# A change to a kernel

A Trainium2 kernel in raw Bass. Each change is traced through the code before it is run; then its result is given, and at the end why.

## The inputs

From the reference program:

~~~python
D_MODEL = 1024
BATCH = 1
SEQ = 256
DEPTH = 2
DEC_BATCH = 8
DEC_SEQ = 4
PAST_LEN = 2048
PAGE_SIZE = 128
N_EVEN = (DEPTH + 1) // 2
N_ODD = DEPTH // 2
RET_HEADS = 4
RET_DK = 128
RET_DV = 128
RET_WIDTH = RET_HEADS * RET_DK
RET_CHUNK = 128
ROPE_BASE = 10000.0
CONV_DIM = D_MODEL // 2
CONV_WIDTH = 3
AB_IN = 4 * RET_WIDTH + 3 * CONV_DIM
AB_OUT = RET_HEADS * RET_DV + CONV_DIM
HG_HEADS = 8
HG_DK = D_MODEL // HG_HEADS
HG_DV = D_MODEL // HG_HEADS
HG_DIM = HG_HEADS * HG_DK
HG_CHUNK = 64
PEER_HEADS = 8
PEER_DK = 256
N_KEYS = 128
N_EXPERTS = N_KEYS * N_KEYS
PEER_TOPK = 16
PEER_BLOCK = 128
NORM_EPS = 1e-6
kernel_name = 'retconv_hgrn2_peer_adaln_step'
_drawn_inputs = setup_inputs
def setup_inputs(seed: int = 0) -> dict:
    key = jax.random.key(seed)
    ks = jax.random.split(key, 24)
    D = D_MODEL
    def nrm(k, shape, s):
        return jax.random.normal(k, shape, jnp.float32) * s
    return {
        'x_prompt': nrm(ks[0], (BATCH, SEQ, D), 1.0),
        'x_sample': nrm(ks[1], (DEC_BATCH, DEC_SEQ, D), 1.0),
        'state_ret': nrm(ks[2], (N_EVEN, DEC_BATCH, RET_HEADS, RET_DK, RET_DV), 0.5),
        'state_conv': nrm(ks[3], (N_EVEN, DEC_BATCH, CONV_WIDTH - 1, CONV_DIM), 1.0),
        'state_hgrn': nrm(ks[4], (N_ODD, DEC_BATCH, HG_HEADS, HG_DK, HG_DV), 0.5),
        'c_prompt': nrm(ks[5], (BATCH, D), 1.0),
        'c_sample': nrm(ks[6], (DEC_BATCH, D), 1.0),
        'ada_w': nrm(ks[7], (DEPTH, D, 6 * D), 0.5 * D ** -0.5),
        'ada_b': nrm(ks[8], (DEPTH, 6 * D), 0.02),
        'norm_mix_g': 1.0 + nrm(ks[9], (DEPTH, D), 0.02),
        'norm_ffn_g': 1.0 + nrm(ks[10], (DEPTH, D), 0.02),
        'ab_w_in': nrm(ks[11], (N_EVEN, D, AB_IN), D ** -0.5),
        'ret_norm_g': 1.0 + nrm(ks[12], (N_EVEN, RET_HEADS, RET_DV), 0.02),
        'conv_w': nrm(ks[13], (N_EVEN, CONV_WIDTH, CONV_DIM), CONV_WIDTH ** -0.5),
        'ab_w_out': nrm(ks[14], (N_EVEN, AB_OUT, D), AB_OUT ** -0.5),
        'hg_w_in': nrm(ks[15], (N_ODD, D, 4 * HG_DIM), D ** -0.5),
        'hg_lower_bounds': nrm(ks[16], (DEPTH, HG_DIM), 0.1),
        'hg_norm_g': 1.0 + nrm(ks[17], (N_ODD, HG_HEADS, HG_DV), 0.02),
        'hg_w_out': nrm(ks[18], (N_ODD, HG_DIM, D), HG_DIM ** -0.5),
        'peer_wq': nrm(ks[19], (DEPTH, D, PEER_HEADS * PEER_DK), D ** -0.5),
        'peer_keys': nrm(ks[20], (DEPTH, PEER_HEADS, 2, N_KEYS, PEER_DK // 2), (PEER_DK // 2) ** -0.5),
        'peer_u': nrm(ks[21], (DEPTH, N_EXPERTS, D), D ** -0.5),
        'peer_v': nrm(ks[22], (DEPTH, N_EXPERTS, D), 0.5),
        'final_norm_g': 1.0 + nrm(ks[23], (D,), 0.02),
    }
def setup_inputs(seed=0):
    import zlib
    import numpy as np
    out = dict(_drawn_inputs(seed))
    spreads = {}
    factors = {'norm_ffn_g': 3.199, 'ret_norm_g': 7.177, 'hg_norm_g': 8.0, 'final_norm_g': 2.904}
    for name, (base, spread) in spreads.items():
        noise = np.random.default_rng([zlib.crc32(name.encode()), seed]).standard_normal(out[name].shape)
        drawn = base * np.exp(spread * noise) if base else spread * noise
        out[name] = __import__('jax').numpy.asarray(drawn.astype(out[name].dtype))
    for name, factor in factors.items():
        out[name] = (out[name] * factor).astype(out[name].dtype)
    return out
~~~

## The kernel

This version passes the check below. Parts that the changes do not touch are left out, as marked.

~~~python
from contextlib import ExitStack
import numpy as np
import concourse.bass as bass
from concourse import mybir
F32 = mybir.dt.float32
F32R = mybir.dt.float32r
U32 = mybir.dt.uint32
ALU = mybir.AluOpType
ACT = mybir.ActivationFunctionType
AX = mybir.AxisListType
P = 128
D_MODEL = 1024
KC = D_MODEL // P
T_PROMPT = 256
N_SEQ, L_SEQ = 8, 4
T_SAMPLE = N_SEQ * L_SEQ
T = T_PROMPT + T_SAMPLE
PAST_LEN = 2048
LAYERS = 2
RET_HEADS = 4
HG_HEADS = 8
# ... lines 22 to 27 left out
NS = N_SEQ + 2
# ... lines 29 to 32 left out
RING = 4
HALF = D_MODEL // 2
ADA, AB_IN, OUT, WQ, EXP, HG_IN = 48, 28, 8, 16, 128, 32
ROWS = 512
SECTIONS = [("ada0a", 16), ("ab_in", AB_IN), ("ada0b", 32), ("ab_out", OUT), ("wq0", WQ), ("u0", EXP), ("ada1", ADA),
            ("v0", EXP), ("hg_in", HG_IN), ("hg_out", OUT), ("wq1", WQ), ("u1", EXP), ("v1", EXP)]
COUNT = dict(SECTIONS)
FIRST, SPLIT, LINEAR = {}, {}, {}
_n = _b = _m = 0
for _name, _count in SECTIONS:
    FIRST[_name], SPLIT[_name], LINEAR[_name] = _n, _b, _m
# ... lines 44 to 48 left out
LOG_GAMMA = np.log(1.0 - 2.0 ** (-5.0 - np.arange(RET_HEADS)))
# ... lines 50 to 65 left out
def trunk(nc, t):
    with ExitStack() as ctx:
# ... lines 68 to 71 left out
        big = sb("big", [P, N_KEYS * T])
        hs = sb("hs", [P, 2, KC, T], F32R)
        raw = sb("raw", [P, RING, D_MODEL])
        spl = sb("spl", [P, 2, 2, D_MODEL], F32R)
        mod = sb("mod", [P, ADA, NS])
        cs = sb("cs", [P, KC, NS])
        choice = sb("choice", [P, 3, T])
        onehot = sb("onehot", [P, 8, P])
        ident = sb("ident", [P, P])
        ones = sb("ones", [P, P])
        iota = sb("iota", [P, P])
        rstd = sb("rstd", [P, T])
# ... lines 84 to 90 stand in the diff
        apart, seconds = (hs[:].rearrange("p a b c -> p (a b c)")[:, 8 * P * w:8 * P * w + 8 * P].rearrange("p (s j e) -> p s j e", s=2, j=4)
                          for w in range(2))
        ret_gain = small[:, 32:36]
        hg_gain = small[:, 36:44]
# ... lines 95 to 118 left out
        q_decay = r0.take(RET_HEADS, T)
        att_decay = r0.take(RET_HEADS, P)
        att_decay_s = r0.take(RET_HEADS, T_SAMPLE)
        key_decay = r0.take(3, RET_HEADS)
        seq_mask = r0.take(N_SEQ)
        roped = r0.take(2 * RET_HEADS, T)
        swapped = r0.take(2 * RET_HEADS, T)
        qd = r0.take(RET_HEADS, T)
        vtok = r0.take(3, RET_HEADS, P)
        ktok = r0.take(3, RET_HEADS, P)
        att = r0.take(3, RET_HEADS, P)
        ret_s1 = r0.take(RET_HEADS, P)
        ret_s2 = r0.take(RET_HEADS, P)
        ret_state = r0.take(N_SEQ, RET_HEADS, P)
# ... lines 133 to 138 left out
        proj1 = r1.take(HG_IN, T)
        logf = r1.take(HG_HEADS, T)
# ... lines 141 to 177 left out
        ada_b = sb("ada_b", [P, LAYERS, ADA])
# ... lines 179 to 182 left out
        raw_landed = [sem(f"raw_landed{s}") for s in range(RING)]
# ... lines 184 to 186 left out
        chain, act_chain = sem("chain"), sem("act_chain")
        c_silu = sem("c_silu")
        ada_full = sem("ada_full")
        ada_row, ada_turned, ada_read = sem("ada_row"), sem("ada_turned"), sem("ada_read")
# ... lines 191 to 197 left out
        sqo_ready, varo_ready, stdo_ready = sem("sqo_ready"), sem("varo_ready"), sem("stdo_ready")
# ... lines 199 to 211 left out
        o_full, o_out = sem("o_full"), sem("o_out")
# ... lines 213 to 217 left out
        def section(eng, name, step, first=False, groups=None):
            n = COUNT[name] // RING
            lo, hi = groups or (0, n)
            if first:
                for s in range(RING):
# ... lines 223 to 225 left out
            if end > lo:
                with eng.Fori(lo, end) as i:
                    for s in range(RING):
                        step(i, s)
            if hi == n:
                for s in range(RING):
# ... lines 232 to 235 left out
        def after(name, i, s, ahead=1):
            if isinstance(i, int) and 4 * i + s + ahead >= COUNT[name]:
                nxt = FOLLOWED.get(name)
                return (SPLIT[nxt], FIRST[nxt] // 4) if nxt and 4 * i + s + ahead == COUNT[name] else None
            return i * 4 + (SPLIT[name] + s + ahead), i + (FIRST[name] // 4 + (s + ahead) // 4)
        @block.sync
        def _(sp):
            def load(name, src, before=None, groups_before=0):
# ... lines 244 to 254 stand in the diff
                section(sp, name, step, first=True)
            load("ada0a", t["ada_w"][0][0:16])
            load("ab_in", t["ab_w_in"], "ada0a", 4)
            load("ada0b", t["ada_w"][0][16:48], "ab_in", 4)
            load("ab_out", t["ab_w_out"], "ada0b", 12)
            load("wq0", t["peer_wq"][0], "ab_out")
            load("u0", t["peer_u"][0], "wq0")
            load("ada1", t["ada_w"][1], "u0", 12)
            load("v0", t["peer_v"][0], "ada1", 24)
# ... lines 264 to 269 left out
        def _(pool):
            for dst, src in ((ident[:], t["ident"]), (ones[:], t["ones"]), (iota[:], t["iota"]),
                             (ada_b[:], t["ada_b"]), (norm_g[:], t["norm_g"]), (small[:, 32:64], t["gains"]),
                             (cs[:], t["c"])):
# ... lines 274 to 280 left out
            def peer(l):
# ... lines 282 to 287 left out
                with pool.Fori(0, T // TOKENS) as i:
                    for g in range(TOKENS // 4):
                        n = i * (TOKENS // 4) + (T // 4 * l + g)
                        pool.wait_ge(second_ready, n + 1)
                        pool.tensor_tensor(apart[:, g % 2], iota[:, None, :].broadcast_to([P, 4, P]),
                                           choice[:, 1, bass.ds(i * TOKENS + 4 * g, 4)][:, :, None].broadcast_to([P, 4, P]),
# ... lines 294 to 306 left out
            def load_state(head, slot):
                pool.dma_start(s_in[:, slot:slot + 1], t["state_hgrn"][:, bass.ds(of_head(head, 1, 0), 1)]).then_inc(s_landed[slot], 16)
            def store_state(head, slot):
                pool.wait_ge(s_updated, of_head(head, 1, 1))
                pool.dma_start(t["hg_s"][:, bass.ds(of_head(head, 1, 0), 1)], s_out[:, slot:slot + 1]).then_inc(s_stored[slot], 16)
            for j in range(2):
                load_state((0, j), j)
            with pool.Fori(0, HG_HEADS // 2 - 1) as pair:
# ... lines 315 to 318 left out
            for j in range(2):
                store_state((HG_HEADS // 2 - 1, j), j)
            for j in range(2):
                pool.wait_ge(s_stored[j], 16 * (HG_HEADS // 2))
# ... lines 323 to 331 left out
        def _(act):
            def high_half(number, group, slot, part):
                act.wait_ge(raw_landed[slot], (group + 1) * 16)
                if not (isinstance(number, int) and number < 2):
                    act.wait_ge(half_done, number * 2 + (part - 3))
                cols = slice(HALF * part, HALF * part + HALF)
                act.activation(spl[:, slot % 2, 0, cols], raw[:, slot, cols], ACT.Copy).then_inc(high_ready, 1)
            def high(number, group, slot):
                high_half(number, group, slot, 0)
                high_half(number, group, slot, 1)
# ... lines 342 to 345 left out
            def read_out(name, reader, groups, first=False):
                if groups[0] == 0:
                    split_high(name, 0, 0)
                    split_high(name, 0, 0, ahead=2, parts=(0,))
                def step(i, s):
                    act.wait_ge(half_done, i * 8 + 2 * (SPLIT[name] + s + 1))
                    reader(i, s)
# ... lines 353 to 372 stand in the diff
                read_out(name, reader, groups, first)
            def only_split(name):
                section(act, name, lambda i, s: split_high(name, i, s))
            def norm(j):
# ... lines 377 to 382 left out
                act.activation(rstd[:], rstd[:], ACT.Sqrt).then_inc(std_ready, 1)
            def high_input(k):
                act.wait_ge(h_ready, k)
                act.activation(hs[:, 0, :, :], h, ACT.Copy).then_inc(h_high, 1)
            def peer(l):
# ... lines 388 to 390 left out
                copy_out(f"wq{l}", query, ACT.Copy, (0, WQ // 4))
                act.wait_ge(x_spilled, 16 * (l + 1))
                def expert_in(i, s):
                    act.activation(gates[:, bass.ds(i * 4 + s, 1), :], ps[:, s % 2:s % 2 + 1, 0:T], ACT.Gelu).then_inc(gelu_ready, 1)
                read_out(f"u{l}", expert_in, groups=(0, topk_row // 4))
                act.wait_ge(topk_done, l + 1)
                act.activation(rstd[:], rstd[:], ACT.Exp).then_inc(exped, 1)
                read_out(f"u{l}", expert_in, groups=(topk_row // 4, EXP // 4))
                if l == 0:
                    act.sem_inc(second_ready, 2)
                with act.Fori(0, T // TOKENS) as i:
                    for g in range(TOKENS // 4):
# ... lines 403 to 405 left out
                        act.wait_ge(apart_squared, n + 1)
                        act.wait_ge(onehot_free, i * TOKENS + (T * l + 4 * g + 4))
# ... lines 408 to 416 stand in the diff
                    act.activation(hs[:, 0, bass.ds(slot, 1), :], gates[:, bass.ds(e, 1), :], ACT.Copy).then_inc(w_high, 1)
                act.wait_ge(w_ready, (T // 4) * (l + 1))
                weight_high(0, 0)
                def expert_out(i, s):
                    split_high(f"v{l}", i, s)
                    if not (isinstance(i, int) and 4 * i + s == EXP - 1):
                        act.wait_ge(half_done, i * 8 + 2 * (SPLIT[f"v{l}"] + s))
                        weight_high(i * 4 + (s + 1), (s + 1) % 2)
# ... lines 425 to 445 stand in the diff
            norm(2)
            high_input(4)
            copy_out("hg_in", proj1, ACT.Silu, (0, 2))
            copy_out("hg_in", proj1, ACT.Sigmoid, (2, 4))
            copy_out("hg_in", proj1, ACT.Copy, (4, 6))
            copy_out("hg_in", proj1, ACT.Silu, (6, 8))
# ... lines 452 to 454 left out
            act.activation(logf, proj1[:, 8:16, :], ACT.Ln).then_inc(log_ready, 1)
            act.wait_ge(gates_ready, 1)
            def stage_head(head, slot):
                for k in range(3):
                    act.activation(stage[:, slot, k:k + 1, :], proj1[:, bass.ds(of_head(head, 1, 8 * k), 1), :], ACT.Copy).then_inc(staged, 1)
# ... lines 460 to 463 left out
            def tokens_out(head):
                for k, dst in enumerate((h_vtok, h_ktok)):
                    act.wait_ge(tok_full, of_head(head, 2, k + 1))
                    act.activation(dst[:, 0:2, :], ps[:, 6 + k, 0:2 * P].rearrange("p (c v) -> p c v", v=P), ACT.Copy)
                    act.activation(dst[0:32, 2, :], ps[0:32, 6 + k, 2 * P:3 * P], ACT.Copy).then_inc(tok_out, 1)
            def output_out(head):
                act.wait_ge(o_full, of_head(head, 1, 1))
                act.activation(h[:, bass.ds(of_head(head, 1, 0), 1), :], ps[:, 0:1, 0:T], ACT.Copy).then_inc(o_out, 1)
# ... lines 472 to 474 left out
            with act.Fori(0, HG_HEADS // 2 - 1) as pair:
# ... lines 476 to 480 left out
            last_pair = HG_HEADS // 2 - 1
# ... lines 482 to 484 left out
            tokens_out((last_pair, 1))
            output_out((last_pair, 1))
# ... lines 487 to 494 stand in the diff
            norm(4)
        @block.vector
        def _(dve):
            chained, taken = Tally(), Tally()
            def link(ins):
                chained.count()
                ins.then_inc(chain, 1)
                dve.wait_ge(chain, chained.at())
            def product():
# ... lines 504 to 506 left out
                return ps[:, bank, :]
            def released():
                dve.wait_ge(glue_free, taken.at())
            def low(number, slot):
                for part in range(2):
                    dve.wait_ge(high_ready, number * 2 + (part + 1))
                    cols = slice(HALF * part, HALF * part + HALF)
                    dve.tensor_tensor(spl[:, slot % 2, 1, cols], raw[:, slot, cols],
# ... lines 515 to 518 left out
            def only_split(name, first=False, groups=None):
                section(dve, name, lambda i, s: split_low(name, i, s), first=first, groups=groups)
            def mean_root(j):
                s = product()
                dve.tensor_scalar(rstd[:], s[:, 0:T], 1.0 / D_MODEL, None, ALU.mult).then_inc(glue_free, 1)
                released()
                dve.tensor_scalar(rstd[:], rstd[:], EPS, None, ALU.add).then_inc(var_ready, 1)
                dve.wait_ge(std_ready, j + 1)
                link(dve.reciprocal(rstd[:], rstd[:]))
            def norm(j):
                l, part = j // 2, 24 * (j % 2)
                gain = norm_g[:, j, :, None].broadcast_to([P, KC, NS])
                link(dve.tensor_scalar(amp[:], mod[:, part + 8:part + 16, :], 1.0, None, ALU.add))
                link(dve.tensor_tensor(amp[:], amp[:], gain, ALU.mult))
                mean_root(j)
                link(dve.tensor_tensor(h, x, rstd[:, None, :].broadcast_to([P, KC, T]), ALU.mult))
                hs_view = h[:, :, T_PROMPT:T].rearrange("p k (s j) -> p k s j", j=L_SEQ)
                for k in range(KC):
                    dve.tensor_scalar(h[:, k, 0:T_PROMPT], h[:, k, 0:T_PROMPT], amp[:, k, 0:1], mod[:, part + k, 0:1],
                                      ALU.mult, ALU.add)
                    per_seq = amp[:, k, 1:9, None].broadcast_to([P, N_SEQ, L_SEQ])
                    ins = dve.tensor_tensor(hs_view[:, k], hs_view[:, k], per_seq, ALU.mult)
                link(ins)
                for k in range(KC):
                    per_seq = mod[:, part + k, 1:9, None].broadcast_to([P, N_SEQ, L_SEQ])
# ... lines 544 to 548 left out
            def add_to_x(k, k_static, bank, gate, freed, freed_value):
                xk = x[:, k, :] if k_static else x[:, bass.ds(k, 1), :]
                xk = xk if k_static else xk.rearrange("p a t -> p (a t)")
                if k_static:
                    gp, gsq = gate[:, k, 0:1], gate[:, k, 1:9]
# ... lines 554 to 558 left out
                dve.tensor_tensor(samp_tmp, bank[:, T_PROMPT:T].rearrange("p (s j) -> p s j", j=L_SEQ),
                                  gsq[:, :, None].broadcast_to([P, N_SEQ, L_SEQ]), ALU.mult).then_inc(freed, 1)
# ... lines 561 to 563 left out
            def project_out(name, gate):
# ... lines 565 to 572 left out
                dve.sem_inc(x_ready, 1)
            def retention():
# ... lines 575 to 581 left out
                dve.tensor_tensor(roped, roped, swapped, ALU.add).then_inc(roped_ready, 1)
                dve.wait_ge(roped_ready, 1)
                dve.tensor_tensor(qd, roped[:, 0:4, :], q_decay, ALU.mult).then_inc(qd_ready, 1)
# ... lines 585 to 587 left out
                released()
                dve.tensor_tensor(ret_vmask[:, :, :], vtok[0:32, 2, 0:1, :].broadcast_to([T_SAMPLE, N_SEQ, P]),
                                  seq_mask[0:32, :, None].broadcast_to([T_SAMPLE, N_SEQ, P]), ALU.mult).then_inc(vmask_ready, 1)
                for c, (_, n) in enumerate(TILES):
                    s = product()
                    dve.tensor_tensor(ktok[0:n, c, :, :], s[0:n, :].rearrange("p (h v) -> p h v", v=P),
                                      key_decay[0:n, c, :, None].broadcast_to([n, RET_HEADS, P]), ALU.mult).then_inc(glue_free, 1)
                for c, (_, n) in enumerate(TILES):
                    s = product()
                    mask = att_decay if n == P else att_decay_s[0:n]
                    dve.tensor_tensor(att[0:n, c, :, 0:n], s[0:n, 0:RET_HEADS * n].rearrange("p (h i) -> p h i", i=n),
# ... lines 599 to 601 left out
                released()
                s = product()
                for hd in range(RET_HEADS):
# ... lines 605 to 607 left out
                for hd in range(RET_HEADS):
                    s = product()
                    dve.tensor_copy(h[:, hd, :], s[:, 0:T]).then_inc(glue_free, 1)
                for hd in range(RET_HEADS):
# ... lines 612 to 616 left out
                    if hd + 1 < RET_HEADS:
                        dve.tensor_tensor(ret_vmask[:, :, :], vtok[0:32, 2, hd + 1:hd + 2, :].broadcast_to([T_SAMPLE, N_SEQ, P]),
                                          seq_mask[0:32, :, None].broadcast_to([T_SAMPLE, N_SEQ, P]), ALU.mult).then_inc(vmask_ready, 1)
                released()
# ... lines 621 to 642 left out
                                                       in1=b, op0=ALU.mult, op1=ALU.add)
                    link(ins)
# ... lines 645 to 661 stand in the diff
                dve.wait_ge(hg_tables, 16 * 5)
                dve.wait_ge(lin_free, LINEAR["hg_out"])
                link(dve.tensor_tensor(lbt, bounds[:, 0, :], bounds[:, 1, :], ALU.max))
                dve.tensor_tensor(bounds, bounds, lbt[:, None, :].broadcast_to([P, 2, HG_HEADS]), ALU.subtract).then_inc(bound_in, 1)
                dve.wait_ge(bound_out, 1)
                link(dve.tensor_tensor(lbt, bounds[:, 0, :], bounds[:, 1, :], ALU.add))
                link(dve.reciprocal(lbt, lbt))
                link(dve.tensor_tensor(lb, bounds[:, 1, :], lbt, ALU.mult))
                link(dve.tensor_scalar(one_lb, lb, -1.0, 1.0, ALU.mult, ALU.add))
                for hd in range(HG_HEADS):
                    f = proj1[:, 8 + hd, :]
# ... lines 673 to 675 left out
                dve.tensor_scalar(proj1[:, 8:16, :], proj1[:, 8:16, :], -1.0, 1.0, ALU.mult, ALU.add).then_inc(gates_ready, 1)
                def halves(v, m):
                    n = T_PROMPT if m > 2 else T
                    w = v[:, 0:n].rearrange("p (n m) -> p n m", m=2 * m)
                    return w[:, :, 0:m], w[:, :, m:2 * m], w[:, :, m - 1:m].broadcast_to([P, n // (2 * m), m])
                def distances(head, slot):
                    b = fac[:, slot, 8, :]
                    link(dve.tensor_tensor_scan(b, restart, logf[:, bass.ds(of_head(head, 1, 0), 1), :].rearrange("p a t -> p (a t)"), 0.0, ALU.mult, ALU.add))
# ... lines 684 to 688 left out
                    for lo, hi, m in ((0, T_PROMPT, P), (T_PROMPT, T, L_SEQ)):
                        bb = b[:, lo:hi].rearrange("p (n m) -> p n m", m=m)
                        dd = fac[:, slot, 7, lo:hi].rearrange("p (n m) -> p n m", m=m)
                        ins = dve.tensor_tensor(dd, bb[:, :, m - 1:m].broadcast_to([P, (hi - lo) // m, m]), bb, ALU.subtract)
# ... lines 693 to 704 left out
                def scores(head, slot):
                    dve.wait_ge(tok_out, of_head(head, 2, 1))
                    dve.tensor_tensor(h_vmask[0:32], h_vtok[0:32, 2:3, :].broadcast_to([T_SAMPLE, N_SEQ, P]),
                                      h_seq_mask[0:32, :, None].broadcast_to([T_SAMPLE, N_SEQ, P]), ALU.mult).then_inc(h_vm_ready, 1)
# ... lines 709 to 718 left out
                    dve.scalar_tensor_tensor(out=h_out[:, bass.ds(of_head(head, 1, 0), 1), :].rearrange("p a v -> p (a v)"), in0=h_s1,
                                             scalar=fac[:, slot, 8, T_PROMPT - 1:T_PROMPT], in1=s[:, P:2 * P], op0=ALU.mult, op1=ALU.add).then_inc(glue_free, 1)
                def update_states(head, slot):
# ... lines 722 to 729 left out
                    released()
                    dve.sem_inc(s_updated, 1)
# ... lines 732 to 734 left out
                with dve.Fori(0, HG_HEADS // 2 - 1) as pair:
# ... lines 736 to 742 left out
                chained.leave(HG_HEADS // 2 - 1)
                taken.leave(HG_HEADS // 2 - 1)
                last_pair = HG_HEADS // 2 - 1
                scores((last_pair, 0), 0)
                decayed((last_pair, 1), 1)
                update_states((last_pair, 0), 0)
# ... lines 749 to 754 stand in the diff
                    split_low(f"u{l}", fed[0] // 4, fed[0] % 4)
                    fed[0] += 1
# ... lines 757 to 762 left out
                released()
                for c in range(3):
                    lists = (LISTS, LISTS, 4)[c]
                    heads = lists // 2
# ... lines 767 to 791 left out
                    best, pos = best_of[c], pos_u[:, 0:heads * TOPK].rearrange("p (h k) -> p h k", k=TOPK)
                    for hd in range(heads):
                        ins = dve.tensor_tensor(comb[:, hd, :].rearrange("p (a b) -> p a b", b=TOPK),
                                                tv[:, hd, 0, :, None].broadcast_to([P, TOPK, TOPK]),
                                                tv[:, hd, 1:2, :].broadcast_to([P, TOPK, TOPK]), ALU.add)
# ... lines 797 to 799 left out
                    for hd in range(heads):
# ... lines 801 to 804 left out
                    for hd in range(heads):
# ... lines 806 to 810 left out
                    for hd in range(heads):
# ... lines 812 to 840 left out
                dve.sem_inc(topk_done, 1)
# ... lines 842 to 845 left out
            def gate_picks(l):
                dve.wait_ge(exped, l + 1)
                for c in range(3):
                    heads = (8, 8, 2)[c]
# ... lines 850 to 854 left out
                for c in range(3):
                    heads = (8, 8, 2)[c]
# ... lines 857 to 859 left out
            def turn_picks(l):
# ... lines 861 to 868 left out
                dve.sem_inc(choice_ready, 1)
            def weigh(l):
                if l == 0:
                    dve.sem_inc(gate_free, 2)
# ... lines 873 to 878 left out
                def apply(i, g):
                    dve.wait_ge(onehot_free, i * TOKENS + (T * l + 4 * g + 4 + 8))
                    w = gates[:, :, bass.ds(i * TOKENS + 4 * g, 4)]
                    dve.tensor_tensor(w, w, ps[:, 6 + g % 2, :].rearrange("p (j e) -> p e j", j=4), ALU.mult).then_inc(gate_free, 1)
# ... lines 883 to 889 left out
                dve.sem_inc(w_ready, T // 4)
            def peer(l):
# ... lines 892 to 895 left out
                dve.tensor_copy(amp[:], mod[:, 40:48, :])
                group = topk(l)
                middle = topk_row // 4 + 1
                only_split(f"u{l}", groups=(group, middle))
                gate_picks(l)
                only_split(f"u{l}", groups=(middle, EXP // 4))
# ... lines 902 to 906 left out
                def weight_low(e, slot):
                    dve.tensor_tensor(hs[:, 1, slot, :], gates[:, bass.ds(e, 1), :].rearrange("p a t -> p (a t)"),
# ... lines 909 to 911 left out
                def expert_out(i, s):
                    split_low(f"v{l}", i, s)
                    if not (isinstance(i, int) and 4 * i + s == EXP - 1):
# ... lines 915 to 919 left out
                for k in range(KC):
                    chained.count()
                    ins = add_to_x(k, True, ps[:, k, :], amp, chain, chained.at())
                    link(ins)
                dve.sem_inc(x_ready, 1)
            dve.wait_ge(ada_read, 2 * 4)
# ... lines 926 to 931 left out
            head_norm(RET_HEADS, roped[:, 0:RET_HEADS, :], proj0[:, 12:16, :], ret_gain, 1)
            low_input(2)
            dve.wait_ge(ada_read, 2 * 12)
            project_out("ab_out", 16)
            peer(0)
            dve.wait_ge(ada_read, 2 * 24)
            norm(2)
# ... lines 939 to 945 stand in the diff
            mean_root(4)
            link(dve.tensor_tensor(h, x, rstd[:, None, :].broadcast_to([P, KC, T]), ALU.mult))
            dve.tensor_tensor(h, h, final_gain[:, :, None].broadcast_to([P, KC, T]), ALU.mult).then_inc(y_ready, 1)
        @block.tensor
        def _(pe):
            made = Tally()
            def bank():
# ... lines 953 to 956 left out
                return ps[:, n, :]
# ... lines 958 to 961 left out
            def linear(name, src, first=False, read=lin_free, read_before=None, groups=None):
                m0 = LINEAR[name] if read_before is None else read_before
                def step(i, s):
                    if not (isinstance(i, int) and 4 * i + m0 + s < 2):
                        pe.wait_ge(read, i * 4 + (m0 + s - 1))
                    for k in range(KC):
                        if k % 4 == 0:
                            pe.wait_ge(low_ready, i * 8 + (2 * (SPLIT[name] + s) + k // 4 + 1))
                        ins = three(ps[:, s % 2, 0:T], s % 2, slice(k * P, k * P + P), src[:, 0, k, :], src[:, 1, k, :],
                                    k == 0, k == KC - 1)
# ... lines 972 to 997 stand in the diff
                for k in range(KC):
                    ins = pe.matmul(s[:, 0:T], ones[:], src[:, k, :], start=k == 0, stop=k == KC - 1)
                ins.then_inc(glue_full, 1)
            def head_squares(heads, src, k):
                pe.wait_ge(sqo_ready, k)
                for hd in range(heads):
                    s = bank()
                    pe.matmul(s[:, 0:T], ones[:], src[:, hd, :], start=True, stop=True).then_inc(glue_full, 1)
            def retention():
                pe.wait_ge(ret_tables, 16 * 10)
                pe.wait_ge(lin_free, LINEAR["ab_out"])
                for c in range(2 * RET_HEADS):
                    s = bank()
                    pe.matmul(s[:, 0:T], swap, proj0[:, c, :], start=True, stop=True).then_inc(glue_full, 1)
                for t0, n in TILES:
                    s = bank()
# ... lines 1014 to 1021 stand in the diff
                    for hd in range(RET_HEADS):
                        ins = pe.transpose(s[0:n, hd * P:hd * P + P], roped[:, 4 + hd, t0:t0 + n], ident[:])
                    ins.then_inc(glue_full, 1)
                for t0, n in TILES:
                    s = bank()
# ... lines 1027 to 1040 stand in the diff
                    s = bank()
                    for c in range(2):
                        pe.matmul(s[:, c * P:c * P + P], vtok[:, c, hd, :], att[:, c, hd, :], start=True, stop=c == 0, skip_group_check=True)
                    pe.matmul(s[:, P:2 * P], ret_s1[:, hd, :], qd[:, hd, P:2 * P], start=False, stop=True, skip_group_check=True)
                    pe.matmul(s[:, T_PROMPT:T], vtok[0:32, 2, hd, :], att[0:32, 2, hd, 0:32], start=True, stop=False, skip_group_check=True)
                    for q in range(N_SEQ):
                        lo = T_PROMPT + L_SEQ * q
# ... lines 1048 to 1061 stand in the diff
                    for c, (t0, n) in enumerate(TILES):
                        ins = pe.transpose(ps[0:n, 6, c * P:c * P + P], stage[:, slot, 2, t0:t0 + n], ident[:])
                    ins.then_inc(tok_full, 1)
                    pe.wait_ge(x_lev_ready, of_head(head, 1, 1))
                    for c, (t0, n) in enumerate(TILES):
                        ins = pe.transpose(ps[0:n, 7, c * P:c * P + P], fac[:, slot, 7, t0:t0 + n], ident[:])
# ... lines 1068 to 1088 left out
                    o = ps[:, 0, :]
# ... lines 1090 to 1105 left out
                    pe.wait_ge(o_out, of_head(head, 1, 1))
                with pe.Fori(0, HG_HEADS // 2) as pair:
# ... lines 1108 to 1110 left out
                made.leave(HG_HEADS // 2)
            def peer(l):
# ... lines 1113 to 1130 left out
                linear(f"u{l}", hs, first=l == 0, read=gelu_ready, read_before=EXP * l, groups=(0, middle))
                pe.wait_ge(picks_ready, l + 1)
                for c in range(2):
                    s = bank()
                    for q in range(3):
                        ins = pe.transpose(s[:, q * P:q * P + P], pick_of[c][:, q, :], ident[:])
                    ins.then_inc(glue_full, 1)
                linear(f"u{l}", hs, read=gelu_ready, read_before=EXP * l, groups=(middle, EXP // 4))
                pe.wait_ge(gelu_ready, EXP * (l + 1))
                pe.wait_ge(choice_ready, l + 1)
                if l == 0:
# ... lines 1142 to 1148 stand in the diff
                            pe.wait_ge(first_ready, i * TOKENS + (T * l + 4 * g + j + 1))
                            if j == 0:
                                pe.wait_ge(second_ready, i * (TOKENS // 4) + (T // 4 * l + g + 1 + 2))
                            pe.matmul(ps[:, 6 + g % 2, j * P:j * P + P], onehot[:, (4 * g + j) % 8, :], seconds[:, g % 2, j, :].bitcast(F32),
                                      start=True, stop=True).then_inc(onehot_free, 1)
                        if l == 0 and g in (1, 3):
                            turn(i + 12, g // 2)
                pe.wait_ge(w_ready, (T // 4) * (l + 1))
                pe.wait_ge(glue_free, made.at())
                if l == 0:
                    pe.wait_ge(ada_read, 2 * 24)
                def expert_out(i, s):
                    e = 4 * i + s if isinstance(i, int) else None
                    pe.wait_ge(w_low, i * 4 + (EXP * l + s + 1))
                    for k in range(KC):
                        if k % 4 == 0:
                            pe.wait_ge(low_ready, i * 8 + (2 * (SPLIT[f"v{l}"] + s) + k // 4 + 1))
                        ins = three(ps[:, k, 0:T], s % 2, slice(k * P, k * P + P), hs[:, 0, s % 2, :], hs[:, 1, s % 2, :],
# ... lines 1167 to 1169 left out
                section(pe, f"v{l}", expert_out, first=True)
                pe.wait_ge(x_ready, 2 * l + 2)
# ... lines 1172 to 1178 stand in the diff
            linear("ab_in", hs, first=True)
            retention()
            head_squares(RET_HEADS, swapped, 2)
            pe.wait_ge(h_low, 2)
            pe.wait_ge(ada_read, 2 * 12)
# ... lines 1184 to 1189 left out
            head_squares(HG_HEADS, logf, 4)
# ... lines 1191 to 1194 left out
def tables():
# ... lines 1196 to 1205 left out
    q_decay = np.broadcast_to(np.exp(lg[:, None] * (in_chunk + 1.0))[None], (P, RET_HEADS, T)).astype(f)
# ... lines 1207 to 1210 left out
    key = np.zeros((P, 3, RET_HEADS))
# ... lines 1212 to 1214 left out
    restart = np.broadcast_to((in_chunk != 0).astype(f), (P, T)).copy()
# ... lines 1216 to 1219 left out
    return {
        "ident": np.eye(P, dtype=f), "ones": np.ones((P, P), f), "iota": np.broadcast_to(np.arange(P, dtype=f), (P, P)).copy(),
# ... lines 1222 to 1226 left out
def kernel(x_prompt, x_sample, state_ret, state_conv, state_hgrn, c_prompt, c_sample,
           ada_w, ada_b, norm_mix_g, norm_ffn_g, ab_w_in, ret_norm_g, conv_w, ab_w_out,
# ... lines 1229 to 1251 left out
    ins = {
        "x": xt.T.reshape(KC, P, T).transpose(1, 0, 2),
        "c": c.T.reshape(KC, P, NS).transpose(1, 0, 2),
        "state_ret": np.asarray(state_ret)[0].transpose(2, 0, 1, 3),
        "state_conv": np.asarray(state_conv)[0].reshape(N_SEQ, 2, 4, P).transpose(3, 2, 0, 1),
        "state_hgrn": np.asarray(state_hgrn)[0].transpose(2, 1, 0, 3),
# ... lines 1258 to 1287 left out
~~~

## The check

Each version is built for the chip and then run in the instruction-level simulator with its race detector on. The run must end, and the outputs must be finite and agree with the reference within bounds. A version can fail by a data race, a semaphore race, a deadlock, NaN or inf, wrong values, a read of memory that it has not written, or a refusal by the build. The simulator fills memory that was never written with NaN and refuses most reads of bytes that still belong to an earlier tile.

## Change 1, to the kernel above

~~~diff
--- before.py
+++ after.py
@@ -84,7 +84,8 @@
         small = sb("small", [P, 96])
         ps = ctx.enter_context(nc.psum_tensor("ps", [P, 8, 512], F32))
         onehot_flat = onehot[:].rearrange("p a b -> p (a b)")
-        cond_rows = rstd[0:NS, 0:ROWS // 2]
+        cond_rows = [onehot_flat[0:NS, ROWS * j:ROWS * j + ROWS] for j in range(2)]
+        half_rows = rstd[0:NS, 0:ROWS // 2]
         best_of = [rstd[:, P * c:P * c + w].rearrange("p (h k) -> p h k", k=TOPK) for c, w in enumerate((P, P, 32))]
         pick_of = [onehot_flat[:, 3 * P * c:3 * P * c + 3 * w].rearrange("p (q i) -> p q i", q=3) for c, w in enumerate((P, P, 32))]
         samp_tmp = small[:, 0:32].rearrange("p (s j) -> p s j", j=L_SEQ)
@@ -244,11 +245,11 @@
                 def step(i, s):
                     if isinstance(i, int) and i == 0:
                         if before is not None and before.startswith("ada"):
-                            sp.wait_ge(ada_full, groups_before)
+                            sp.wait_ge(ada_full, 4 * groups_before + s - 3)
                         elif before is not None:
                             sp.wait_ge(low_ready, 2 * (SPLIT[before] + COUNT[before] + s - 3))
                     elif name.startswith("ada"):
-                        sp.wait_ge(ada_full, i + groups_before)
+                        sp.wait_ge(ada_full, i * 4 + (4 * groups_before + s - 3))
                     else:
                         sp.wait_ge(low_ready, i * 8 + 2 * (SPLIT[name] + s - 3))
                     sp.dma_start(raw[:, s, :], src[i * 4 + s]).then_inc(raw_landed[s], 16)
@@ -353,20 +354,31 @@
                     split_high(name, i, s, ahead=2, parts=(1,))
                     split_high(name, i, s, ahead=3, parts=(0,))
                 section(act, name, step, first=first, groups=groups)
-            def cond_row(g, r):
-                act.wait_ge(ada_full, g + 1)
-                act.activation(cond_rows, ps[0:NS, 0, 256 * r:256 * r + 256], ACT.Copy).then_inc(ada_row, 1)
-            def cond_column(g, r, layer, chunk):
+            def cond_row(g):
+                act.wait_ge(ada_full, 4 * g + 4)
+                act.activation(cond_rows[g % 2], ps[0:NS, 6 + g % 2, :], ACT.Copy).then_inc(ada_row, 2)
+            def cond_column(g):
+                act.wait_ge(ada_turned, 2 * g + 2)
+                for q in range(4):
+                    c = 4 * g + q
+                    ins = act.activation(mod[:, c, :], ps[:, g % 2, NS * q:NS * q + NS], ACT.Identity, bias=ada_b[:, 0, c:c + 1])
+                ins.then_inc(ada_read, 2)
+            def conditioning(groups):
+                for g in groups:
+                    cond_row(g)
+                    if g > groups[0]:
+                        cond_column(g - 1)
+                cond_column(groups[-1])
+            def next_row(g, r):
+                act.wait_ge(ada_full, g * 4 + 4)
+                act.activation(half_rows, ps[0:NS, 0, 256 * r:256 * r + 256], ACT.Copy).then_inc(ada_row, 1)
+            def next_column(g, r, chunk):
                 act.wait_ge(ada_turned, g * 2 + (r + 1))
                 for q in range(2):
                     c = chunk + (2 * r + q)
                     ins = act.activation(mod[:, bass.ds(c, 1), :].rearrange("p a n -> p (a n)"), ps[:, 1, NS * q:NS * q + NS],
-                                         ACT.Identity, bias=ada_b[:, layer, bass.ds(c, 1)])
+                                         ACT.Identity, bias=ada_b[:, 1, bass.ds(c, 1)])
                 ins.then_inc(ada_read, 1)
-            def conditioning(g):
-                for r in range(2):
-                    cond_row(g, r)
-                    cond_column(g, r, 0, 4 * g)
             def copy_out(name, dst, func, groups, first=False):
                 def reader(i, s):
                     act.activation(dst[:, bass.ds(i * 4 + s, 1), :], ps[:, s % 2:s % 2 + 1, 0:T], func).then_inc(lin_free, 1)
@@ -408,9 +420,9 @@
                         act.activation(seconds[:, g % 2], apart[:, g % 2].bitcast(F32), ACT.Relu, bias=1.0, scale=-1.0).then_inc(second_ready, 1)
                         if l == 0:
                             if g in (2, 4):
-                                cond_column(i + 12, g // 2 - 1, 1, i * 4)
+                                next_column(i + 12, g // 2 - 1, i * 4)
                             if g in (0, 2):
-                                cond_row(i + 12, g // 2)
+                                next_row(i + 12, g // 2)
                 if l == 0:
                     high(SPLIT["v0"], FIRST["v0"] // 4, 0)
                 def weight_high(e, slot):
@@ -425,21 +437,20 @@
                 section(act, f"v{l}", expert_out)
             act.wait_ge(const_landed, 16 * 7)
             act.activation(cs[:], cs[:], ACT.Silu).then_inc(c_silu, 1)
-            for g in range(4):
-                conditioning(g)
+            conditioning(range(4))
             high(0, FIRST["ab_in"] // 4, 0)
             norm(0)
             high_input(1)
             copy_out("ab_in", proj0, ACT.Copy, (0, 3), first=True)
             copy_out("ab_in", proj0, ACT.Silu, (3, 4))
             copy_out("ab_in", proj0, ACT.Copy, (4, 7))
-            for g in range(4, 12):
-                conditioning(g)
+            conditioning(range(4, 12))
             high(SPLIT["ab_out"], FIRST["ab_out"] // 4, 0)
             act.wait_ge(sqo_ready, 1)
             act.activation(swapped[:, 0:RET_HEADS, :], h[:, 0:RET_HEADS, :], ACT.Square).then_inc(sqo_ready, 1)
-            act.wait_ge(varo_ready, 1)
-            act.activation(roped[:, 0:RET_HEADS, :], roped[:, 0:RET_HEADS, :], ACT.Sqrt).then_inc(stdo_ready, 1)
+            for hd in range(RET_HEADS):
+                act.wait_ge(varo_ready, hd + 1)
+                act.activation(roped[:, hd, :], roped[:, hd, :], ACT.Sqrt).then_inc(stdo_ready, 1)
             high_input(2)
             only_split("ab_out")
             peer(0)
@@ -487,8 +498,9 @@
             act.wait_ge(o_out, HG_HEADS)
             act.wait_ge(sqo_ready, 3)
             act.activation(logf, h, ACT.Square).then_inc(sqo_ready, 1)
-            act.wait_ge(varo_ready, 2)
-            act.activation(proj1[:, 8:16, :], proj1[:, 8:16, :], ACT.Sqrt).then_inc(stdo_ready, 1)
+            for hd in range(HG_HEADS):
+                act.wait_ge(varo_ready, RET_HEADS + hd + 1)
+                act.activation(proj1[:, 8 + hd, :], proj1[:, 8 + hd, :], ACT.Sqrt).then_inc(stdo_ready, 1)
             high_input(5)
             only_split("hg_out")
             peer(1)
@@ -645,17 +657,18 @@
                 link(dve.tensor_tensor(h[:, 4:8, :], h[:, 4:8, :], proj0[:, 16:20, :], ALU.mult))
             def head_norm(heads, mean, gate, gain, k):
                 dve.sem_inc(sqo_ready, 1)
+                link(dve.tensor_tensor(gate, gate, gain[:, :, None].broadcast_to([P, heads, T]), ALU.mult))
+                link(dve.tensor_tensor(gate, gate, h[:, 0:heads, :], ALU.mult))
                 for hd in range(heads):
                     s = product()
                     dve.tensor_scalar(mean[:, hd, :], s[:, 0:T], 1.0 / P, EPS, ALU.mult, ALU.add).then_inc(glue_free, 1)
-                released()
-                dve.sem_inc(varo_ready, 1)
-                dve.wait_ge(stdo_ready, k)
-                link(dve.reciprocal(mean, mean))
-                o = h[:, 0:heads, :]
-                link(dve.tensor_tensor(o, o, mean, ALU.mult))
-                link(dve.tensor_tensor(o, o, gate, ALU.mult))
-                link(dve.tensor_tensor(o, o, gain[:, :, None].broadcast_to([P, heads, T]), ALU.mult))
+                    released()
+                    dve.sem_inc(varo_ready, 1)
+                for hd in range(heads):
+                    dve.wait_ge(stdo_ready, k + hd)
+                    link(dve.reciprocal(mean[:, hd, :], mean[:, hd, :]))
+                    ins = dve.tensor_tensor(h[:, hd, :], gate[:, hd, :], mean[:, hd, :], ALU.mult)
+                link(ins)
                 dve.sem_inc(mixer_done, 1)
                 dve.sem_inc(h_ready, 1)
             def hgrn():
@@ -749,6 +762,7 @@
                 scores((last_pair, 1), 1)
                 update_states((last_pair, 1), 1)
                 dve.sem_inc(state_ready, 1)
+                dve.wait_ge(o_out, HG_HEADS)
             def topk(l):
                 fed = [0]
                 def feed():
@@ -939,7 +953,7 @@
             low_input(4)
             only_split("hg_in")
             hgrn()
-            head_norm(HG_HEADS, proj1[:, 8:16, :], proj1[:, 24:32, :], hg_gain, 2)
+            head_norm(HG_HEADS, proj1[:, 8:16, :], proj1[:, 24:32, :], hg_gain, RET_HEADS + 1)
             low_input(5)
             project_out("hg_out", 16)
             peer(1)
@@ -972,26 +986,33 @@
                         if k % 4 == 3:
                             ins.then_inc(half_done, 1)
                 section(pe, name, step, first=first, groups=groups)
-            def condition(g, group):
-                for s in range(RING):
-                    pe.wait_ge(raw_landed[s], (group + 1) * 16)
-                if not (isinstance(g, int) and g == 0):
-                    pe.wait_ge(ada_row, g * 2)
+            def condition(out, group):
                 for k in range(KC):
-                    ins = pe.matmul(ps[0:NS, 0, :], cs[:, k, :], raw[:, k // 2, ROWS * (k % 2):ROWS * (k % 2) + ROWS],
+                    if k % 2 == 0:
+                        pe.wait_ge(raw_landed[k // 2], (group + 1) * 16)
+                    ins = pe.matmul(out, cs[:, k, :], raw[:, k // 2, ROWS * (k % 2):ROWS * (k % 2) + ROWS],
                                     start=k == 0, stop=k == KC - 1)
-                ins.then_inc(ada_full, 1)
+                    if k % 2:
+                        ins.then_inc(ada_full, 1)
+            def condition_first(g, start=False):
+                if g > 1:
+                    pe.wait_ge(ada_row, 2 * (g - 1))
+                condition(ps[0:NS, 6 + g % 2, :], (FIRST["ada0a"] // 4 + g) if g < 4 else (FIRST["ada0b"] // 4 + g - 4))
+                if not start:
+                    turn_first(g - 1)
+            def turn_first(g):
+                pe.wait_ge(ada_row, 2 * (g + 1))
+                if g > 1:
+                    pe.wait_ge(ada_read, 2 * (g - 1))
+                for q in range(4):
+                    ins = pe.matmul(ps[:, g % 2, NS * q:NS * q + NS], cond_rows[g % 2][:, P * q:P * q + P], ident[0:NS, 0:NS], start=True, stop=True)
+                ins.then_inc(ada_turned, 2)
             def turn(g, r):
                 pe.wait_ge(ada_row, g * 2 + (r + 1))
-                if not (isinstance(g, int) and g == 0 and r == 0):
-                    pe.wait_ge(ada_read, g * 2 + r)
+                pe.wait_ge(ada_read, g * 2 + r)
                 for q in range(2):
-                    ins = pe.matmul(ps[:, 1, NS * q:NS * q + NS], cond_rows[:, P * q:P * q + P], ident[0:NS, 0:NS], start=True, stop=True)
+                    ins = pe.matmul(ps[:, 1, NS * q:NS * q + NS], half_rows[:, P * q:P * q + P], ident[0:NS, 0:NS], start=True, stop=True)
                 ins.then_inc(ada_turned, 1)
-            def condition_all(g):
-                condition(g, (FIRST["ada0a"] // 4 + g) if g < 4 else (FIRST["ada0b"] // 4 + g - 4))
-                turn(g, 0)
-                turn(g, 1)
             def sum_squares(src, j):
                 pe.wait_ge(sq_ready, j + 1)
                 s = bank()
@@ -1014,8 +1035,8 @@
                     for hd in range(RET_HEADS):
                         ins = pe.transpose(s[0:n, hd * P:hd * P + P], proj0[:, 8 + hd, t0:t0 + n], ident[:])
                     ins.then_inc(glue_full, 1)
-                condition_all(4)
-                condition_all(5)
+                condition_first(4, start=True)
+                condition_first(5)
                 pe.wait_ge(roped_ready, 1)
                 for t0, n in TILES:
                     s = bank()
@@ -1027,14 +1048,14 @@
                     for hd in range(RET_HEADS):
                         ins = pe.matmul(s[0:n, hd * n:hd * n + n], roped[:, 4 + hd, t0:t0 + n], roped[:, hd, t0:t0 + n], start=True, stop=True)
                     ins.then_inc(glue_full, 1)
-                condition_all(6)
+                condition_first(6)
                 pe.wait_ge(glue_free, made.at(-3))
                 for c in range(2):
                     s = bank()
                     for hd in range(RET_HEADS):
                         ins = pe.matmul(s[:, hd * P:hd * P + P], ktok[:, c, hd, :], vtok[:, c, hd, :], start=True, stop=True)
                     ins.then_inc(glue_full, 1)
-                condition_all(7)
+                condition_first(7)
                 pe.wait_ge(qd_ready, 1)
                 pe.wait_ge(glue_free, made.at(-1))
                 for hd in range(RET_HEADS):
@@ -1048,14 +1069,15 @@
                         ins = pe.matmul(s[:, lo:lo + L_SEQ], ret_state[:, q, hd, :], qd[:, hd, lo:lo + L_SEQ],
                                         start=False, stop=q == N_SEQ - 1, skip_group_check=True)
                     ins.then_inc(glue_full, 1)
-                condition_all(8)
+                condition_first(8)
                 for hd in range(RET_HEADS):
                     pe.wait_ge(vmask_ready, hd + 1)
                     for g in range(2):
                         s = bank()
                         pe.matmul(s, ktok[0:32, 2, hd, :], ret_vmask[:, 4 * g:4 * g + 4, :], start=True, stop=True).then_inc(glue_full, 1)
                 for g in range(9, 12):
-                    condition_all(g)
+                    condition_first(g)
+                turn_first(11)
             def hgrn():
                 def head_products(head, slot):
                     pe.wait_ge(staged, of_head(head, 3, 3))
@@ -1142,7 +1164,8 @@
                     pe.sem_inc(onehot_free, 8)
                 with pe.Fori(0, T // TOKENS) as i:
                     if l == 0:
-                        condition(i + 12, i + FIRST["ada1"] // 4)
+                        pe.wait_ge(ada_row, i * 2 + 24)
+                        condition(ps[0:NS, 0, :], i + FIRST["ada1"] // 4)
                     for g in range(TOKENS // 4):
                         pe.wait_ge(gate_free, i * (TOKENS // 4) + ((T // 4) * l + g + 1))
                         for j in range(4):
@@ -1172,7 +1195,8 @@
             pe.wait_ge(const_landed, 16 * 7)
             pe.wait_ge(c_silu, 1)
             for g in range(4):
-                condition_all(g)
+                condition_first(g, start=g == 0)
+            turn_first(3)
             pe.wait_ge(ada_read, 2 * 4)
             sum_squares(h, 0)
             pe.wait_ge(h_low, 1)
~~~

### Trace

1. Hunks in order.
- `cond_rows` becomes two [10,512] views of `onehot_flat` (2×512 of its 1024 columns); `half_rows` takes the old `rstd` view.
- SP: `ada_full` thresholds go to four counts per group, per ring slot.
- ACT: `cond_row`/`cond_column` pipelined over PSUM banks 6/7 (rows) and 0/1 (columns); `next_row`/`next_column` serve ada1; the Sqrt is issued per head.
- DVE: `head_norm` folds gain and `h` into `gate` early, then works per head; a new `wait_ge(o_out, HG_HEADS)` ends `hgrn`; the second call passes k = 5.
- PE: `condition` waits per slot and increments `ada_full` on odd k; `condition_first`/`turn_first` replace `condition_all`; the peer loop waits for `ada_row` itself.

2. Can SP overwrite a raw slot while PE reads it? Slot s holds k=2s and 2s+1, and the increment sits on the odd k, so slot s of group n is read at `ada_full` = 4n+s+1. At i=1 in ada0a, `i * 4 + (4 * groups_before + s - 3)` gives s+1, which is group 0's slot s. ab_in with 4 groups before waits 13+s, which is group 3's value. ada0b at i=1 waits 17+s (group 4). ab_out with 12 waits 45+s (group 11). v0 with 24 waits 93+s (group 23). All match. MATMULs complete in program order on PE (the Trainium skill's TensorE page), so the odd k's increment covers the even one.

3. Does each matmul read landed bytes? `if k % 2 == 0: pe.wait_ge(raw_landed[k // 2], (group + 1) * 16)` precedes both reads of slot k//2. Closed.

4. Rows, banks 6/7, start. PE g=0 writes bank 6, g=1 bank 7, with no wait. g=2 waits `ada_row` ≥ 2, which is `cond_row(0)`'s increment of 2, so bank 6 has been read. g=3 waits 4. g=4 waits 6 (`cond_row(2)`). g=11 waits 20 (`cond_row(9)`). ACT's `cond_row(g)` waits 4g+4, all eight matmuls. A write and a read of the same bank never overlap.

5. `cond_rows[g % 2]` reuse. ACT's order is row0, row1, col0, row2, col1, row3, col2, col3. Before row2, col0 waited `ada_turned` ≥ 2, so `turn_first(0)` had finished reading buffer 0. Generally row g follows col g-2, which waited 2g-2. The second call begins at row4 after col3 (8), so turns 2 and 3 are over. Closed.

6. Columns, banks 0/1. `turn_first(g)` waits `ada_row` ≥ 2(g+1) and, for g>1, `ada_read` ≥ 2(g-1), which is col g-2. For g=2 that is 2 after col0; for g=11 it is 20 after col9. Neighbouring turns use the other bank, so ACT and PE do not meet. The output is [128,10] from lhsT [10,128] and ident [10,10], at columns 0 to 39; each matmul is its own group, so cleared bits harm nothing.

7. Do these banks meet other users? After group 3, `pe.wait_ge(ada_read, 2 * 4)` frees 0/1 before ab_in's linear. In retention, `pe.wait_ge(lin_free, LINEAR["ab_out"])` frees them again. Banks 6/7 during retention run beside `bank()`, whose rotation is left out. The printed hgrn writes 6 and 7 by hand while `bank()` products are in use, and weighing writes them by hand too, which suits a rotation over 2 to 5. The printed lines show no conflict; the exact line is unseen.

8. Could the pipeline deadlock? PE: condition 0, condition 1, turn 0, condition 2, turn 1, condition 3, turn 2, turn 3. turn 0 needs row0; condition 2 needs row0; turn 1 needs row1. Row1 needs condition 1 only; col0 needs turn 0; row2 needs condition 2, which PE issues before turn 1; col1 needs turn 1. No cycle. In retention, condition 4 runs alone (`start=True`), then condition 5 and turn 4 wait for row4, which ACT reaches after the ab_in copies. Between, PE waits on DVE products; DVE's next printed wait on conditioning is 24, after head_norm. The tail `turn_first(11)` gives `ada_turned` = 24, which col11 waits for. Closed.

9. Handover to ada1. After twelve groups `ada_full`=48, `ada_row`=24, `ada_turned`=24, `ada_read`=24. Loop i=0: `ada_row` ≥ 24 passes, condition brings `ada_full` to 52; `next_row(12, 0)` waits 52, row count 25; `turn(12, 0)` waits 25 and `ada_read` 24; `next_column` waits `ada_turned` 25. The second half gives 26. i=1 waits 26, so bank 0 has been read. i=11 waits 46, and the end is 48, matching `2 * 24`. At i=0 bank 0 was released by `gelu_ready`. Closed.

10. Is `onehot` still in use by conditioning when `pick_of` or the one-hots are written? DVE's `dve.wait_ge(ada_read, 2 * 12)` precedes `peer(0)`, and col11 follows turn 11. The rows are written by ACT before PE reads them, so nothing unwritten is read. `half_rows` keeps its earlier bytes and place in the weighing loop.

11. `head_norm`, early products. `gate` (proj0 12:16; proj1 24:32) is multiplied while ACT squares `h`: both only read `h`. PE's printed reads of proj0 are channels 0 to 11; `stage_head` reads proj1 channels 0 to 23, so gate has no other reader. In hgrn `h` comes from ACT's `output_out`; the added `o_out` ≥ 8 orders it before the DVE read. In retention, DVE's copies into `h[:, hd, :]` count in `glue_free`, and `released()` follows. Both products are linked.

12. Per-head handshake. DVE writes mean[hd], `released()` waits for its completion, then `varo_ready` rises to hd+1. ACT waits hd+1, takes the root in place, and raises `stdo_ready`; DVE waits k+hd = 1..4. Second call: `varo_ready` 5..12 against `RET_HEADS + hd + 1`, `stdo_ready` 5..12 against 5+hd. DVE's next mean head is disjoint from ACT's. For eight heads DVE frees every product without waiting on ACT, so PE's banks keep moving.

13. Final writes. The reciprocal is linked before its use. `h[:, hd, :]` is overwritten only after ACT's Square of `h`: Square raises `sqo_ready`, PE waits 2 (or 4), and DVE takes its products. Earlier heads' h writes have no link of their own; VectorE is strict FIFO and each is followed by later linked instructions, the last `link(ins)` standing before `h_ready`. Operands are SBUF on all partitions, so no start quadrants differ. The value is h·gate·gain/std, as before up to rounding.

14. Engine rules. `cond_row` reads one whole 2 KiB bank into SBUF, a legal ScalarE read; `cond_column` has a [P,1] bias and a static index. Dynamic indices remain only in `next_column`. SBUF does not grow.

15. Weighing: no fault stands. The riskiest access is the row accumulator in banks 6/7, closed by `pe.wait_ge(ada_row, 2 * (g - 1))`; what stays open is the unseen bank rotation. The forecast is a pass.

Verdict before the run: it passes the check (chance of passing: 86 in 100).

### Result

The version passed the check.

## Why change 1 passed

A near version failed with a data race:

~~~text
RaceCondition: Single-core race (core 0)
READ(big) without proper synchronization with prior op WRITE(big) which is Activation instruction #1389, but this READ is only synchronized with Activation instructions through #1388.
Prior Instruction I-2989 : ACT Activation wait:S[o_full]>=8 out=[dt.float32@big_set+4320:[[36864, 128], [1, 288]]] in=[dt.float32@ps_set:[[4096, 128], [1, 288]], 0, 1, 0] func=ActivationFunctionType.Copy  update:S[o_out]++1
[cut]
~~~

From that version to this one:

~~~diff
--- before.py
+++ after.py
@@ -763,4 +763,5 @@
                 update_states((last_pair, 1), 1)
                 dve.sem_inc(state_ready, 1)
+                dve.wait_ge(o_out, HG_HEADS)
             def topk(l):
                 fed = [0]
~~~

The easiest place to break is the moved read of `h`. `head_norm` now runs `link(dve.tensor_tensor(gate, gate, h[:, 0:heads, :], ALU.mult))` after its `sem_inc`, with only the gain product between. Before the change, DVE read `h` here only after `dve.wait_ge(stdo_ready, k)`. In the HGRN call that wait stands behind ACT's `act.wait_ge(o_out, HG_HEADS)`, its Square, and PE's squares, so all eight copies into `h` had finished. The early product loses that order.

The added `dve.wait_ge(o_out, HG_HEADS)`, the last line of `hgrn`, restores it. Each head's `output_out` copies PSUM bank 0 into `h` and raises `o_out` by one, so 8 means every copy has completed.

The near version differs by this one line. Its message names the writer: I-2989, the Activation Copy that waits on `o_full` >= 8, the eighth head's `output_out`, Activation #1389. The read of `big` was ordered only through #1388, one instruction short. The reader is not printed; likely it is the `gate` by `h` product. #1388 is likely the last Copy of `tokens_out((last_pair, 1))`; the `tok_out` wait printed in `scores` asks only for the first of that call's two increments, so the order through #1388 rests on lines left out.

The deciding rule comes from the code and the message, and agrees with the Trainium skill's big-picture page: engines run in parallel and are ordered only by semaphores.

On a chip. No chip run of this version is shown, and a pass in the simulator leaves that open.

The trace in hindsight. The forecast was right. Step 11 decided it: it saw that "`h` comes from ACT's `output_out`" and closed the early read with "the added `o_out` ≥ 8". The near run shows that this line is needed.

One clause of step 8 is false, without harm to the forecast: condition 5 does not wait for row4, because its `pe.wait_ge(ada_row, 2 * (g - 1))` asks for 8, which `cond_row(3)` already gave; only turn 4 waits for row4.

Step 15 named the accumulator in banks 6/7 as the riskiest access; the near run points to the read of `h` instead. Step 7 inferred a bank rotation of 2 to 5 from printed lines and marked the exact line unseen. The pass shows that the simulator found no conflict there, though it prints no rotation.

To carry over. When a change moves an engine's read ahead of a semaphore round trip, list which other engines' writes that round trip used to order, and check that waits covering all of those writes, directly or through other engines, stand before the read's new place.
